# A change to a kernel

A Trainium2 kernel in raw Bass. Each change is traced through the code before it is run; then its result is given, and at the end why.

## The inputs

From the reference program:

~~~python
D_MODEL = 1024
BATCH = 1
SEQ = 512
DEPTH = 1
DEC_BATCH = 8
DEC_SEQ = 1
PAST_LEN = 2048
PAGE_SIZE = 128
HEAD_DIM = 64
GDN_HEADS = 8
FOX_HEADS = 8
GDN_WIDTH = GDN_HEADS * HEAD_DIM
FOX_WIDTH = FOX_HEADS * HEAD_DIM
MIX_WIDTH = GDN_WIDTH + FOX_WIDTH
CONV_WIDTH = 4
GDN_CHUNK = 64
FOX_BLOCK = 128
PROJ_SPLITS = (GDN_WIDTH, GDN_WIDTH, GDN_WIDTH, GDN_WIDTH, GDN_HEADS, GDN_HEADS, FOX_WIDTH, FOX_WIDTH, FOX_WIDTH, FOX_HEADS)
PROJ_WIDTH = 4 * GDN_WIDTH + 2 * GDN_HEADS + 3 * FOX_WIDTH + FOX_HEADS
PEER_HEADS = 8
N_KEYS = 128
N_EXPERTS = N_KEYS * N_KEYS
PEER_TOPK = 16
PEER_DK_HALF = 128
PEER_BLOCK = 256
N_MOD = 6
EPS = 1e-6
kernel_name = 'hymba_gdn_fox_peer_adaln_step'
~~~

The reference program's inputs, by name, type and shape:

~~~text
x_prompt: float32 [1, 512, 1024]
x_sample: float32 [8, 1, 1024]
cache_k: float32 [1, 160, 128, 8, 64]
cache_v: float32 [1, 160, 128, 8, 64]
cache_logf: float32 [1, 160, 128, 8]
state_conv: float32 [1, 8, 3, 1536]
state_delta: float32 [1, 8, 8, 64, 64]
page_table: int32 [8, 16]
c_prompt: float32 [1, 1024]
c_sample: float32 [8, 1024]
w_mod: float32 [1, 1024, 6144]
b_mod: float32 [1, 6144]
w_in: float32 [1, 1024, 3608]
conv_w: float32 [1, 4, 1536]
a_log: float32 [1, 8]
dt_bias: float32 [1, 8]
gdn_norm_w: float32 [1, 64]
fox_fb: float32 [1, 8]
w_out: float32 [1, 1024, 1024]
peer_wq: float32 [1, 1024, 2048]
peer_subkeys: float32 [1, 8, 2, 128, 128]
peer_u: float32 [1, 16384, 1024]
peer_v: float32 [1, 16384, 1024]
final_norm_w: float32 [1024]
~~~

## The kernel

This version passes the check below. Parts that the changes do not touch are left out, as marked.

~~~python
from contextlib import ExitStack
from dataclasses import dataclass
import concourse.bass as bass
from concourse import mybir
F32 = mybir.dt.float32
U32 = mybir.dt.uint32
I32 = mybir.dt.int32
ALU = mybir.AluOpType
ACT = mybir.ActivationFunctionType
AXX = mybir.AxisListType.X
P = 128
D_MODEL, SEQ, NB = 1024, 512, 8
HEADS, HD = 8, 64
WID = HEADS * HD
PAGES = 16
KT = D_MODEL // P
TILES = SEQ // P
TOK = SEQ + NB
CONV = 3 * WID
TAPS = 4
# ... lines 21 to 27 stand in the diff
GATES_W = 24
SLOTW = 536
LATE = 1
# ... lines 31 to 46 left out
def hybrid_decoder_step(nc, a, o):
    ctx = ExitStack()
    with ctx:
        sems = {}
        def S(name):
            if name not in sems:
                sems[name] = ctx.enter_context(nc.semaphore(name))
            return sems[name]
# ... lines 55 to 58 left out
        ident = sb("ident", [P, P])
        ones = sb("ones", [P, P])
        upper = sb("upper", [P, P])
        lower = sb("lower", [P, P])
# ... lines 63 to 65 left out
        small = sb("small", [P, 1024])
        RING = sb("RING", [P, 3, KT * SLOTW])
# ... lines 68 to 71 left out
        R2 = sb("R2", [P, 14700])
        banks = [ctx.enter_context(nc.psum_tensor(f"bank{i}", [P, 512], F32)) for i in range(8)]
        def part(_t, _at, _n, /, **dims):
            v = _t[:, _at:_at + _n]
            if not dims:
                return v
            names = list(dims)
            return v.rearrange(f"row ({' '.join(names)}) -> row {' '.join(names)}", **{k: dims[k] for k in names[1:]})
# ... lines 80 to 89 left out
        PS = R2[:, 2048:2048 + PROJ]
# ... lines 91 to 99 stand in the diff
        FQO = part(HFLAT, 2048, 2048, j=4, t=SEQ)
# ... lines 101 to 110 left out
        BATCH = [[part(R2, 4096 + b * 3584 + i * 512, 512, m=4, c=P) for i in range(7)] for b in range(2)]
# ... lines 112 to 130 left out
        SLOT2 = RING[:, 2, :]
        SC = part(SLOT2, 0, 1088, h=HEADS, b=NB, g=17)
        LG = SLOT2[:, 1088:2112]
        LP = part(SLOT2, 2112, 1024, h=HEADS, b=NB, g=PAGES)
# ... lines 135 to 223 left out
        LOGF = part(small, 380, 40, t=5, h=8)
# ... lines 225 to 238 left out
        SMX = small[:, 846:847]
# ... lines 240 to 245 stand in the diff
        NW = RQ64[:, 136:200]
# ... lines 247 to 256 stand in the diff
            return m[:, :].rearrange("p (o c) -> p o c", o=1).to_broadcast([P, 4, P])
        def fox_out(j):
            return (EX if j == 0 else FQ[:, j - 1, :]).rearrange("p (t c) -> p t c", t=TILES)
        samp_d = dram("samp_d", [NB, 6, 512])
        sgate_d = dram("sgate_d", [3, NB, 8])
# ... lines 262 to 271 left out
        def take_bank(job, pool):
            n = taken[pool]
            taken[pool] += 1
            size = len(pools[pool])
            b = pools[pool][n % size]
            if n >= size:
                nc.tensor.wait_ge(S(f"bank{b}_free"), n // size)
            job_of[job] = (b, n // size + 1)
            newest[0] = job
            return banks[b]
        def full_bank(eng, job):
            b, use = job_of[job]
            eng.wait_ge(S(f"bank{b}_full"), use)
            return banks[b]
        def job_done(eng, job):
            b, use = job_of[job]
            eng.wait_ge(S(f"bank{b}_full"), use)
        def job_read(eng, job):
            b, use = job_of[job]
            eng.wait_ge(S(f"bank{b}_free"), use)
        def full(job):
            return S(f"bank{job_of[job][0]}_full")
        def free(job):
            return S(f"bank{job_of[job][0]}_free")
# ... lines 296 to 301 left out
        before = [next((m for m in range(n - 1, -1, -1) if slot_of[m] == slot_of[n]), None) for n in range(len(chunks))]
# ... lines 303 to 312 left out
        FOX_STEPS = 34
        LEVELS_END = FOX_STEPS + 7 * LATE
        MOD_AT = (1, 4, 7, 10, 13, 16, 19, 22)
        KEYS_BEFORE = 19
# ... lines 317 to 323 stand in the diff
            return [bb for bb in range(NB) if value_turn(4 * bb + 3) + behind == z]
# ... lines 325 to 341 left out
        STEPS = 16
# ... lines 343 to 354 left out
        FIRST_EVENT = {1: 10, 2: 8, 3: 8}
# ... lines 356 to 358 left out
        for tile in range(1, TILES):
            slots = post_slots(tile)
            begin = delta_slots()
            at = FIRST_EVENT[tile] + len(begin)
# ... lines 363 to 389 left out
        def _(pe):
            def mm(out, lhsT, rhs, start=True, stop=True, sem=None, **k):
                i = nc.tensor.matmul(out, lhsT, rhs, start=start, stop=stop, **k)
                if sem is not None:
                    i.then_inc(sem, 1)
                return i
            def tr(out, in_, sem=None):
                n = in_.shape[0]
                i = nc.tensor.transpose(out, in_, ident[0:n, 0:n])
                if sem is not None:
                    i.then_inc(sem, 1)
# ... lines 401 to 445 left out
            def samples_out(name, w):
# ... lines 447 to 454 left out
            def narrow_out(name, w, cols, n_cols):
                b = take_bank(name, "D")
                for t in range(5):
                    n = P if t < 4 else NB
                    for k in range(KT):
                        last = t == 4 and k == KT - 1
# ... lines 461 to 467 left out
            pe.wait_ge(S("hT_ready"), 10)
# ... lines 469 to 474 stand in the diff
                    samples_out(name, w)
# ... lines 476 to 481 stand in the diff
            samples_out("gz", w)
            narrow_out("gab", w, slice(512, 512 + GATES_W), GATES_W)
# ... lines 484 to 489 left out
            def decay_sums():
# ... lines 491 to 494 left out
                mm(b[:, 32:64], ones[:, :], g32, sem=full("gsum"))
            def forget_rows(i):
                b = take_bank(("frow", i), "D")
                for t in range(i + 1):
                    at = b[0:8, t * P:(t + 1) * P]
# ... lines 500 to 505 stand in the diff
                for t in range(TILES):
                    tr(b[:, t * P:(t + 1) * P], CACT[:, cb % 2, t * P:(t + 1) * P], full(("cvT", cb)) if t == 3 else None)
            for g, name in enumerate(("gq", "gk", "gv")):
# ... lines 509 to 517 left out
                    decay_sums()
# ... lines 519 to 524 stand in the diff
                pe.wait_ge(S("tails"), 12)
                for q in range(3):
# ... lines 527 to 539 stand in the diff
                h, i = divmod(u, 4)
# ... lines 541 to 555 left out
            def fox_values(u):
                h, i = divmod(u, 4)
                job_read(pe, ("pT", u))
                b = take_bank(("fo", u), "D")
# ... lines 560 to 574 stand in the diff
                tr(b[0:64, 0:P], M64, full("smT"))
            def sample_max_spread():
                pe.wait_ge(S("sample_softmax"), 2)
                b = take_bank("smB", "D")
                mm(b[:, 0:64], ones[0:64, :], TDG[0:64, :], sem=full("smB"))
            def sample_sums():
                pe.wait_ge(S("sample_softmax"), 4)
                b = take_bank("ssum", "D")
                mm(b[:, 0:64], ones[:, :], M64, sem=full("ssum"))
            def head_weights(rows, bb, g):
                at = bb * 17 + g
                return SLOT2[rows, at:at + 31 * 34 + 1:34]
            def sample_values(n):
# ... lines 588 to 595 left out
                if q == 3:
                    pe.wait_ge(S(f"vnew_in{bb % 2}"), 16 * (bb // 2 + 1))
                    mm(b[0:32, :], head_weights(slice(0, 1), bb, 16), VNEW[:, (bb % 2) * 512:(bb % 2) * 512 + 512], False, True, full(("pv", bb)))
            def sample_turn(bb):
                job_read(pe, ("pv", bb))
# ... lines 601 to 612 stand in the diff
                if 1 <= u < 33:
# ... lines 614 to 634 left out
            def decay(i, hb):
                b = take_bank(("dec", i, hb), "D")
                for m, h in enumerate(range(hb, HEADS, 2)):
                    mm(b[:, m * P:(m + 1) * P], G[:, i, h:h + 1].to_broadcast([P, P]), upper[:, :],
                       sem=full(("dec", i, hb)) if m == 3 else None)
# ... lines 640 to 660 left out
                    mm(b[:, m * P:(m + 1) * P], M[:, m, :], X[:, m, :] if lv else ident[:, :], sem=full(("T", i, hb, lv)) if m == 3 else None)
            def correct(i, hb, lv, name):
                T, AT, AQ, X, Y, M0, M1 = delta(i).BATCH[hb]
# ... lines 664 to 702 left out
            def state_step(i):
                b = take_bank(("dS", i), "D")
                for j in range(4):
                    mm(b[:, j * P:(j + 1) * P], delta(i).kG[:, j * P:(j + 1) * P], delta(i).VN[:, 2 * j:2 * j + 2, :].rearrange("p h d -> p (h d)"),
                       sem=full(("dS", i)) if j == 3 else None)
# ... lines 708 to 718 left out
            def mix_part(t, c, w, ks, last=None):
                n = P if t < 4 else NB
                job = ("wo", c, t)
                if job not in job_of:
                    take_bank(job, "D")
                    first = ks[0]
                else:
                    first = None
                last = last or (last is None and t > 0 and ks[-1] == KT - 1)
# ... lines 728 to 893 left out
            def value_pair(g, n, s_):
# ... lines 895 to 897 left out
                first, last = h == 0 and s_ == 0, h == PH - 1 and s_ == STEPS - 2
# ... lines 899 to 940 left out
        def _(act):
# ... lines 942 to 972 left out
            def sample_rows(job, col, func, scale=1.0):
                b = full_bank(act, job)
                for g in range(4):
                    A(PS[0:NB, col + g * P:col + (g + 1) * P], b[32 * g:32 * g + NB, 0:P], func, scale=scale).then_inc(S("sample_cols"), 1)
                    cols_done[0] += 1
                act.wait_ge(S("sample_cols"), cols_done[0])
                act.sem_inc(free(job), 1)
# ... lines 980 to 1009 left out
            def conv_silu(cb):
# ... lines 1011 to 1013 left out
                A(CACT[:, cb % 2, :], CACC[:, cb % 2, :], ACT.Silu).then_inc(S("conv_act"), 1)
            for g, name in enumerate(("gq", "gk", "gv")):
                for j in range(4):
# ... lines 1017 to 1020 left out
                    A(CACC[:, cb % 2, :], b[:, :], ACT.Copy, scale=CW[:, 3, cb:cb + 1]).then_inc(S("conv_last_tap"), 1)
# ... lines 1022 to 1029 stand in the diff
                    A(small[:, 754:786], small[:, 754:786], ACT.Exp).then_inc(S("decays"), 1)
                    A(small[:, 722:754], small[:, 722:754], ACT.Exp).then_inc(S("decays"), 1)
                    act.wait_ge(S("forget_cleared"), 1)
                    for i in range(TILES):
                        b = full_bank(act, ("frow", i))
                        rows = slice(32 * i, 32 * i + 8)
                        if i:
                            A(FORGET[rows, 0:i * P], b[0:8, 0:i * P], ACT.Copy).then_inc(S("forget_cols"), 1)
                            act.wait_ge(S("forget_cols"), i)
                        A(FORGET[rows, i * P:(i + 1) * P], b[0:8, i * P:(i + 1) * P], ACT.Copy, scale=-1.0).then_inc(free(("frow", i)), 1)
            conv_silu(11)
            A(FQO[64:P, :, :], FQ[64:P, :, :], ACT.Copy).then_inc(S("odd_queries"), 1)
            act.sem_inc(S("sample_ready"), 1)
# ... lines 1043 to 1046 left out
            def roots(i):
                act.wait_ge(S("gdn_ss"), i + 1)
                A(RQ, RQ, ACT.Sqrt, bias=EPSB).then_inc(S("gdn_root"), 1)
            for u in range(32):
                w = P * (u % 4 + 1)
                b = full_bank(act, ("sc", u))
                act.wait_ge(S("fox_max"), u + 1)
# ... lines 1054 to 1063 stand in the diff
                    squares(0)
                if u == 31:
                    roots(0)
                if u == SRULE_AT[0] + 2:
# ... lines 1068 to 1075 stand in the diff
                A(HT[:, half * 4:half * 4 + 4, i * P:i * P + n], b[:, 0:4 * n].rearrange("p (k n) -> p k n", k=4),
                  ACT.Copy).then_inc(free(("oT", i, half)), 1)
            def out_roots(i):
                act.wait_ge(S("o_ss"), i + 1)
                A(RQO, RQO, ACT.Sqrt, scale=1.0 / HD, bias=EPSB).then_inc(S("o_root"), 1)
            def pair_turned(i, half):
                d = delta(i)
                for name, dst in ((("kb", d.TKB), ("qG", d.TQG))[:2 if i else 1] if half else (("q", d.TQ), ("k", d.TK))):
                    b = full_bank(act, ("t" + name, i))
                    A(dst, b[:, :].rearrange("p (j c) -> p j c", j=4), ACT.Copy).then_inc(free(("t" + name, i)), 1)
# ... lines 1086 to 1089 left out
            def solve_out(i, hb, lv):
# ... lines 1091 to 1093 left out
                A(delta(i).BATCH[hb][0], b[:, :].rearrange("p (m c) -> p m c", m=4), ACT.Copy,
                  scale=1.0 if i < LATE else -1.0).then_inc(free(("T", i, hb, lv)), 1)
# ... lines 1096 to 1281 left out
        def _(dve):
            V = nc.vector
            count = [0]
            def step(ins):
                count[0] += 1
                ins.then_inc(S("dve_steps"), 1)
            def settle():
                dve.wait_ge(S("dve_steps"), count[0])
# ... lines 1290 to 1360 left out
            def key_group(n):
                dve.wait_ge(S("kprod"), n + 1)
                V.tensor_reduce(SC[:, :, n // 4, (n % 4) * 4:(n % 4) * 4 + 4].rearrange("p h g -> p g h"),
# ... lines 1364 to 1371 stand in the diff
            job_read(dve, "gab")
# ... lines 1373 to 1403 left out
            for t0, n, tt in both:
                step(V.reciprocal(BETA[0:n, t0:t0 + tt, :], BETA[0:n, t0:t0 + tt, :]))
                step(V.scalar_tensor_tensor(G[0:n, t0:t0 + tt, :], G[0:n, t0:t0 + tt, :], -1.0,
# ... lines 1407 to 1412 stand in the diff
                V.tensor_copy(small[:, 722:754], b[:, 32:64]).then_inc(free("gsum"), 1)
                job_read(dve, "gsum")
                settle()
# ... lines 1416 to 1424 stand in the diff
                dve.wait_ge(S("conv_last_tap"), cb + 1)
# ... lines 1426 to 1432 left out
                dve.sem_inc(free(("cv", cb)), 1)
# ... lines 1434 to 1437 left out
            for cb in range(12):
                conv_block(cb)
                if cb >= 2:
# ... lines 1441 to 1446 stand in the diff
            conv_tokens(11)
            def tails_out():
                for q in range(3):
                    b = full_bank(dve, ("tail", q))
# ... lines 1451 to 1464 stand in the diff
                V.tensor_reduce(NM[:, u:u + 1], banks[job_of[("sc", u)][0]][:, 0:w], AXX, ALU.max, negate=True)\
# ... lines 1466 to 1486 left out
                V.tensor_reduce(SSM[SR, 2:4], t, AXX, ALU.add).then_inc(S("srule"), 1)
# ... lines 1488 to 1496 left out
                dve.sem_inc(S("srule"), 1)
# ... lines 1498 to 1511 left out
                    dve.sem_inc(S("srule"), 1)
            def srule_out():
# ... lines 1514 to 1518 left out
                V.tensor_reduce(SSM[SR, 2:3], t, AXX, ALU.add).then_inc(S("srule"), 1)
            def srule_gate():
                dve.wait_ge(S("srule_act"), 3)
                o_ = SV[SR, 4, :]
                step(V.reciprocal(SSM[SR, 4:5], SSM[SR, 4:5]))
                settle()
# ... lines 1525 to 1555 stand in the diff
                step(V.tensor_tensor(SC[:, :, :, 0:16], SC[:, :, :, 0:16],
                                     LNB.rearrange("p (b h o) -> p h b o", h=8, o=1).to_broadcast([P, 8, 8, 16]), ALU.add))
                settle()
                V.tensor_reduce(M64, flat(SC), AXX, ALU.max).then_inc(S("sample_softmax"), 1)
            def sample_max():
                b = full_bank(dve, "smT")
                V.tensor_reduce(SMX[0:64, :], b[0:64, 0:P], AXX, ALU.max).then_inc(free("smT"), 1)
                job_read(dve, "smT")
                V.tensor_scalar(TDG[0:64, :], ident[0:64, 0:64], SMX[0:64, :], None, ALU.mult).then_inc(S("sample_softmax"), 1)
            def sample_shift():
# ... lines 1566 to 1569 left out
            def sample_exp_sums():
                dve.wait_ge(S("sexp"), 1)
                V.tensor_reduce(M64, flat(SC), AXX, ALU.add).then_inc(S("sample_softmax"), 1)
            def sample_probs():
# ... lines 1574 to 1589 left out
            def norm_sums(i):
                v8 = conv_heads(i)[2]
                dve.wait_ge(S("gdn_sq"), i + 1)
                V.tensor_reduce(RQ, (SQ if i else SQ_FIRST).rearrange("p (n d) -> p n d", d=HD), AXX, ALU.add).then_inc(S("gdn_ss"), 1)
                step(V.tensor_tensor(v8, v8, wide(BETA[:, i, :], HD), ALU.mult))
            def norm_scale(i):
                q8, k8, _ = conv_heads(i)
                dve.wait_ge(S("gdn_root"), i + 1)
                step(V.reciprocal(RQ, RQ))
                settle()
                step(V.tensor_scalar(RQ[:, 0:8], RQ[:, 0:8], HD ** -0.5, None, ALU.mult))
                step(V.tensor_tensor(k8, k8, wide(RQ[:, 8:16], HD), ALU.mult))
                settle()
                step(V.tensor_tensor(q8, q8, wide(RQ[:, 0:8], HD), ALU.mult))
                settle()
                dve.sem_inc(S("normed"), 1)
# ... lines 1606 to 1613 stand in the diff
                      SRULE_AT[4] - 1: ((srule_sums, 3, 0), (srule_sums, 3, 1)), SRULE_AT[4]: ((srule_sums, 3, 2), (srule_sums, 3, 3))}
            def sample_heads_at(z):
                for bb in sample_at(z, 1):
                    sample_heads(bb)
# ... lines 1618 to 1623 stand in the diff
                if u < 32:
# ... lines 1625 to 1682 left out
            def decayed(i, hb):
                D, AT, AQ = delta(i).BATCH[hb][0:3]
# ... lines 1685 to 1692 left out
            def mask(i, hb, lv):
                AT, M = delta(i).BATCH[hb][1], delta(i).BATCH[hb][5 + lv % 2]
# ... lines 1695 to 1777 left out
                    V.scalar_tensor_tensor(h[:, cs], x[:, cs], r, b[:, :], ALU.mult, ALU.mult).then_inc(free(("scale", t, c)), 1)
# ... lines 1779 to 2011 left out
            def sample_sums():
# ... lines 2013 to 2089 left out
        def _(pool):
# ... lines 2091 to 2094 left out
            T = nc.gpsimd.tensor_tensor
            n = [0]
            def step(ins):
                n[0] += 1
                ins.then_inc(S("pool_steps"), 1)
                pool.wait_ge(S("pool_steps"), n[0])
            pool.wait_ge(S("tables_in"), 80)
            job_done(pool, last_job[2])
            nc.gpsimd.indirect_dma_start(LG, None, a["cache_logf"][0].rearrange("n p h -> n (p h)"),
                                         bass.IndirectOffsetOnAxis(ap=PTI, axis=0)).then_inc(S("logf_pages"), 16)
            def key_product(n):
                pages_ready(pool, n)
# ... lines 2107 to 2120 stand in the diff
            pool.wait_ge(S("kprod"), 32)
            nc.gpsimd.memset(FQO[0:64, :, :], 0.0).then_inc(S("fox_zero"), 1)
            pool.wait_ge(S("odd_queries"), 1)
# ... lines 2124 to 2132 stand in the diff
            for u in range(34):
                if u == SRULE_AT[1]:
                    pool.wait_ge(S("srule"), 2)
                    T(SSPV[SR].rearrange("p v k -> p k v"), SS0[SR], over_v(SV[SR, 1, :]), ALU.mult).then_inc(S("srule_pool"), 1)
                if u == SRULE_AT[2]:
                    pool.wait_ge(S("srule"), 3)
                    T(SSP[SR], over_v(SV[SR, 1, :]), over_k(SV[SR, 2, :]), ALU.mult).then_inc(S("srule_pool"), 1)
                if u == SRULE_AT[3]:
                    pool.wait_ge(S("srule"), 4)
                    T(SSPV[SR].rearrange("p v k -> p k v"), SS0[SR], over_v(SV[SR, 0, :]), ALU.mult).then_inc(S("srule_pool"), 1)
            def mask(i, hb, lv):
                AT, M = delta(i).BATCH[hb][1], delta(i).BATCH[hb][5 + lv % 2]
# ... lines 2145 to 2176 left out
        def _(sp):
            def load(dst, src, sem, **k):
                sp.dma_start(dst, src, **k).then_inc(S(sem), 16)
            stored = {}
            def store(dst, src, sem):
                sp.dma_start(dst, src, allow_slow_non_contiguous=src.shape[-1] == 1).then_inc(S(sem), 16)
                stored[sem] = stored.get(sem, 0) + 16
# ... lines 2184 to 2195 left out
            def mod_store(j):
                sp.wait_ge(S("mod_row"), 4 * (j + 1))
                for g in range(4):
                    at = j * 512 + g * P
# ... lines 2200 to 2215 left out
            load(BIAS[:, 0, :], a["dt_bias"].to_broadcast([P, 8]), "tables_in")
            load(BIAS[:, 1, :], a["fox_fb"].to_broadcast([P, 8]), "tables_in")
            load(BIAS[:, 2, :], a["a_log"].to_broadcast([P, 8]), "tables_in")
# ... lines 2219 to 2224 stand in the diff
                for g in range(4):
                    load(pages(m)[:, g, :], a[cache][0, bass.ds(numbers[g], 1)].rearrange("o p h d -> p (o h d)"), f"kv_in{buffer_of(m)}")
            def key_pages(n):
                numbers = page_numbers(n)
                b, q = divmod(n, 4)
                if q == 0:
                    if b >= 2:
                        sp.wait_ge(S("kprod"), 4 * (b - 1))
                    load(QB[:, b % 2, :], samp_d[b:b + 1, 4, :].to_broadcast([P, 512]), f"qb_in{b % 2}")
# ... lines 2234 to 2244 stand in the diff
                cache_group("cache_k", n, page_numbers(n))
            job_read(sp, ("fq", 4))
            store(samp_d[:, 4, :], PS[0:NB, COL_FQ:COL_FQ + 512], "samp_out")
            sp.wait_ge(S("samp_out"), 16)
# ... lines 2249 to 2275 left out
            chunk(10)
# ... lines 2277 to 2317 stand in the diff
                for sem in ("samp_out", "samples_out"):
                    sp.wait_ge(S(sem), stored[sem])
                sp.sem_inc(S("psbuf_free"), 1)
                load(SS0[0:64].rearrange("p k v -> p (k v)"), a["state_delta"][0].rearrange("b h k v -> (b h) (k v)"), "srule_in")
                for n in range(4):
                    load(SV[0:64, n, :], samp_d[:, n, :].rearrange(by_head, h=8), "srule_in")
                load(SSM[0:64, 0:1], sgate_d[0].rearrange("b (h o) -> b h o", o=1), "srule_in", allow_slow_non_contiguous=True)
                load(SSM[0:64, 1:2], sgate_d[1].rearrange("b (h o) -> b h o", o=1), "srule_in", allow_slow_non_contiguous=True)
                load(NW, a["gdn_norm_w"].to_broadcast([P, HD]), "srule_in")
            def value_pages(n):
# ... lines 2328 to 2335 left out
                if n >= 2:
                    cache_group("cache_v", 32 + n, numbers)
                if q == 0:
# ... lines 2339 to 2344 stand in the diff
                sp.wait_ge(S("normed"), t + 1)
                store(gt_d[t], GT[:, t, :], "spilled")
# ... lines 2347 to 2358 stand in the diff
                    load(OGS, samp_d[:, 5, :], "ogs_in")
# ... lines 2360 to 2362 left out
                if z == FOX_STEPS:
                    for sem in ("mod_out0", "mod_out1"):
                        sp.wait_ge(S(sem), 256)
                    sp.wait_ge(S("spilled"), 16 * (TILES - LATE))
# ... lines 2367 to 2465 left out
def kernel(**inputs):
# ... lines 2467 to 2473 left out
    laid = {name: value for name, value in inputs.items() if name not in split}
# ... lines 2475 to 2479 left out
        laid[name] = _np.stack([by_partition(w[:, n:n + 512]) for n in range(0, w.shape[1], 512)])
    w = _np.asarray(inputs["w_in"])[0]
    for name, lo, hi in (("gq", COL_Q, COL_K), ("gk", COL_K, COL_V), ("gv", COL_V, COL_Z),
                         ("fq", COL_FQ, COL_FK), ("fk", COL_FK, COL_FV), ("fv", COL_FV, COL_FF)):
        laid["w_" + name] = by_partition(w[:, lo:hi])
    laid["w_gz"] = by_partition(_np.concatenate([w[:, COL_Z:COL_FQ], w[:, COL_FF:PROJ]], axis=1))
# ... lines 2486 to 2491 stand in the diff
        ins[name] = nc.dram_tensor("in_" + name, v.shape, _mybir.dt.from_np(v.dtype), kind="ExternalInput").ap()
# ... lines 2493 to 2497 left out
~~~

## The check

Each version is built for the chip and then run in the instruction-level simulator with its race detector on. The run must end, and the outputs must be finite and agree with the reference within bounds. A version can fail by a data race, a semaphore race, a deadlock, NaN or inf, wrong values, a read of memory that it has not written, or a refusal by the build. The simulator fills memory that was never written with NaN and refuses most reads of bytes that still belong to an earlier tile. The race detector takes semaphore waits and drains, with what follows from them, as order. Queue order serves between TensorE's matmuls and transposes, except in the row-tile case below; on another engine it does not order a compute instruction's write after an earlier compute instruction's read, whatever the distance. It also counts as data races, when nothing orders them, two engines on one PSUM bank and 32-partition quadrant, reads included; two matmuls from different row tiles of one tiling mode into one bank and quadrant; and two Pool instructions in which different Q7 cores both read or both write the same 16 partitions, the cores being counted from each operand's start partition. A wait on an engine's compute instruction covers its earlier compute instructions. Most reads of SBUF or PSUM bytes last written under another tensor's name are refused, padding included.

## Change 1, to the kernel above

~~~diff
--- before.py
+++ after.py
@@ -21,7 +21,7 @@
 NEXP, NKEY, TOPK, PH = 16384, 128, 16, 8
 NEG = -1.0e30
 EPS = 1e-6
-SRULE_AT = (16, 19, 22, 25, 29)
+SRULE_AT = (7, 10, 13, 16, 20)
 COL_Q, COL_K, COL_V, COL_Z, COL_AB, COL_FQ, COL_FK, COL_FV = 0, 512, 1024, 1536, 2048, 2064, 2576, 3088
 COL_FF = 3600
 PROJ = 3608
@@ -91,9 +91,10 @@
         CACC = part(R2, 6144, 1024, n=2, c=512)
         CACT = part(R2, 7168, 1024, n=2, c=512)
         ints = R2[:, 7176:7688].bitcast(I32).rearrange("p (n c) -> p n c", n=4)
-        SCW = part(R2, 0, 2048, n=4, c=512)
-        SST = part(R2, 10760, 1536, n=3, c=512)
-        PSC = R2[:, 9224:9224 + CONV]
+        SCW = part(R2, 9216, 1536, j=TAPS, c=3 * P)
+        SST = part(R2, 10760, 1152, j=3, c=3 * P)
+        PSQ = part(R2, 8704, 384, n=3, c=P)
+        PSC = part(R2, 5696, 384, n=3, c=P)
         TAILO = R2[:, 6656:6656 + CONV]
         HFLAT = HT[:, :, :].rearrange("p k t -> p (k t)")
         PT = part(HFLAT, 1024, 1024, n=2, c=512)
@@ -240,6 +241,8 @@
         PTI = small[:, 834:835].bitcast(U32)
         SSM = small[:, 836:846]
         LNB = RQ64[:, 0:64]
+        NEW_LOGF = part(small, 896, 64, b=NB, h=8)[0:NB]
+        NEW_SCORE = part(small, 960, 64, h=8, b=NB)[0:NB]
         M64 = RQ64[:, 64:128]
         SN = RQ64[:, 128:136]
         OGS = MV[0:NB, 3, 512:1024]
@@ -247,10 +250,6 @@
         PTB = RQ64[0:1, 200:328].bitcast(I32)
         CWN = small[0:48, 896:1024]
         EPSB = small[:, 561:562]
-        def SRAW(g):
-            return PS[0:NB, g * 512:(g + 1) * 512]
-        def SCONV(g):
-            return PSC[0:NB, g * 512:(g + 1) * 512]
         def wide(v, n):
             return v.rearrange("p (m o) -> p m o", o=1).to_broadcast([v.shape[0], v.shape[1], n])
         def FOUR(m):
@@ -317,7 +316,7 @@
         def keys_at(cb):
             return range(KEYS_BEFORE + cb * (32 - KEYS_BEFORE) // 12, KEYS_BEFORE + (cb + 1) * (32 - KEYS_BEFORE) // 12)
         def value_turn(n):
-            return 18 + n if n < 16 else FOX_STEPS + (max(0, (n - 16) // 2 - 1) if LATE == 1 else (n - 16) * 7 * LATE // 16)
+            return 10 + n if n < 16 else FOX_STEPS + (max(0, (n - 16) // 2 - 1) if LATE == 1 else (n - 16) * 7 * LATE // 16)
         def values_at(z):
             return [n for n in range(32) if value_turn(n) == z]
         def sample_at(z, behind):
@@ -469,6 +468,23 @@
             samples_out("fq", ring_ready(pe, "fq"))
             samples_out("fv", w)
             last_job.append(newest[0])
+            def forget_turns():
+                pe.wait_ge(S("logf_pages"), 16)
+                for half in range(2):
+                    b = take_bank(("lp", half), "D")
+                    for m in range(4):
+                        h = half * 4 + m
+                        tr(b[:, m * P:(m + 1) * P], LG.rearrange("p (n h) -> p h n", h=HEADS)[:, h, :], full(("lp", half)) if m == 3 else None)
+            def forget_sums():
+                job_read(pe, ("lp", 0))
+                job_read(pe, ("lp", 1))
+                for half in range(2):
+                    rhs = SLOT2[:, 2112 + half * 512:2112 + half * 512 + 512]
+                    b = take_bank(("lsum", half), "D")
+                    mm(b[:, :], lower[:, :], rhs, sem=full(("lsum", half)))
+                    b = take_bank(("ltot", half), "D")
+                    mm(b[:, :], ones[:, :], rhs, sem=full(("ltot", half)))
+            forget_turns()
             for name in ("fq", "fk"):
                 w = ring_ready(pe, name)
                 if name == "fk":
@@ -476,6 +492,8 @@
                 for j in range(4):
                     project((name, j), "A", lambda k: w[:, k, j * P:(j + 1) * P], lambda k: HT[:, k, 0:SEQ])
                 last_job.append(newest[0])
+                if name == "fq":
+                    forget_sums()
             w = ring_ready(pe, "gz")
             for t in range(TILES):
                 tokens_out("gz", t, w)
@@ -500,6 +518,11 @@
                     mm(at, LOGF[:, t, :], upper[:, :] if t == i else lower[:, :], True, t >= i - 1, full(("frow", i)) if t == i else None)
                     for x in range(t + 1, i):
                         mm(at, LOGF[:, x, :], ones[:, :], False, x == i - 1)
+            def new_rows():
+                pe.wait_ge(S("new_rows"), 2)
+                b = take_bank("new", "D")
+                mm(b[:, 0:64], ones[0:NB, :], NEW_LOGF.rearrange("p b h -> p (b h)"))
+                mm(b[0:1, 64:128], ones[0:NB, 0:1], NEW_SCORE.rearrange("p h b -> p (h b)"), sem=full("new"))
             def conv_back(cb):
                 pe.wait_ge(S("conv_act"), cb + 1)
                 b = take_bank(("cvT", cb), "D")
@@ -519,6 +542,7 @@
                 if g == 1:
                     for i in range(TILES):
                         forget_rows(i)
+                    new_rows()
             conv_back(10)
             conv_back(11)
             def tail_turns():
@@ -527,13 +551,6 @@
                     b = take_bank(("tail", q), "D")
                     for j in range(4):
                         tr(b[0:3, j * P:(j + 1) * P], TAILI[:, q * 4 + j, :], full(("tail", q)) if j == 3 else None)
-            def forget_turns():
-                pe.wait_ge(S("logf_pages"), 16)
-                for half in range(2):
-                    b = take_bank(("lp", half), "D")
-                    for m in range(4):
-                        h = half * 4 + m
-                        tr(b[:, m * P:(m + 1) * P], LG.rearrange("p (n h) -> p h n", h=HEADS)[:, h, :], full(("lp", half)) if m == 3 else None)
             def head_of(h):
                 return slice((h % 2) * HD, (h % 2) * HD + HD), h // 2
             def fox_scores(u):
@@ -560,15 +577,6 @@
                 for k in range(i + 1):
                     mm(b[:, 0:HD], PT[:, u % 2, k * P:(k + 1) * P], VT[:, k, h * HD:(h + 1) * HD], k == 0, k == i,
                        full(("fo", u)) if k == i else None)
-            def forget_sums():
-                job_read(pe, ("lp", 0))
-                job_read(pe, ("lp", 1))
-                for half in range(2):
-                    rhs = SLOT2[:, 2112 + half * 512:2112 + half * 512 + 512]
-                    b = take_bank(("lsum", half), "D")
-                    mm(b[:, :], lower[:, :], rhs, sem=full(("lsum", half)))
-                    b = take_bank(("ltot", half), "D")
-                    mm(b[:, :], ones[:, :], rhs, sem=full(("ltot", half)))
             def sample_max_turn():
                 pe.wait_ge(S("sample_softmax"), 1)
                 b = take_bank("smT", "D")
@@ -601,12 +609,13 @@
                 b = take_bank(("pt", bb), "D")
                 for j in range(4):
                     mm(b[:, j:j + 1], VHEAD[:, bb % 2, j * P:(j + 1) * P], ones[:, 0:1], sem=full(("pt", bb)) if j == 3 else None)
-            steps = {0: tail_turns, 1: forget_turns, 3: forget_sums, 10: sample_max_turn, 12: sample_max_spread, 16: sample_sums}
+            steps = {1: sample_max_turn, 3: sample_max_spread, 7: sample_sums}
             def sample_turns(z):
                 for n in values_at(z):
                     sample_values(n)
                 for bb in sample_at(z, 2):
                     sample_turn(bb)
+            tail_turns()
             for u in range(FOX_STEPS):
                 if u < 32:
                     fox_scores(u)
@@ -1022,8 +1031,10 @@
                     A(TAILI[:, cb, :], b[:, 509:512], ACT.Copy).then_inc(S("tails"), 1)
                     if cb >= 1:
                         conv_silu(cb - 1)
-                sample_rows((name, 4), g * 512, ACT.Copy)
-                act.sem_inc(S("sample_raw"), 1)
+                b = full_bank(act, (name, 4))
+                A(PSQ[:, g, :], b[:, 0:P], ACT.Copy).then_inc(S("sample_raw"), 1)
+                act.wait_ge(S("sample_raw"), g + 1)
+                act.sem_inc(free((name, 4)), 1)
                 if g == 1:
                     act.wait_ge(S("gsums"), 1)
                     A(small[:, 690:722], small[:, 658:690], ACT.Exp).then_inc(S("decays"), 1)
@@ -1054,10 +1065,10 @@
                 if u >= 2:
                     job_done(act, ("pT", u - 2))
                 A(PR[:, u % 2, 0:w], b[:, 0:w], ACT.Exp, bias=NM[:, u:u + 1], accum_out=RS[:, u:u + 1]).then_inc(free(("sc", u)), 1)
-                if u == 12:
-                    act.wait_ge(S("sconv_done"), 3)
-                    A(PSC[0:NB, :], PSC[0:NB, :], ACT.Silu).then_inc(S("sconv_silu"), 1)
-                if u == 14:
+                if u == 2:
+                    act.wait_ge(S("sconv_done"), 1)
+                    A(PSC, PSC, ACT.Silu).then_inc(S("sconv_silu"), 1)
+                if u == 5:
                     act.wait_ge(S("sample_softmax"), 3)
                     A(SLOT2[:, 0:1088], SLOT2[:, 0:1088], ACT.Exp).then_inc(S("sexp"), 1)
                 if u == 28:
@@ -1068,8 +1079,9 @@
                     act.wait_ge(S("srule"), 1)
                     A(SSM[0:64, 4:6], SSM[0:64, 2:4], ACT.Sqrt, bias=EPSB[0:64, :]).then_inc(S("srule_act"), 1)
                     A(SSM[0:64, 6:7], SSM[0:64, 1:2], ACT.Exp).then_inc(S("srule_act"), 1)
-            act.wait_ge(S("srule"), 5)
-            A(SSM[0:64, 4:5], SSM[0:64, 2:3], ACT.Sqrt, scale=1.0 / HD, bias=EPSB[0:64, :]).then_inc(S("srule_act"), 1)
+                if u == SRULE_AT[4] + 2:
+                    act.wait_ge(S("srule"), 5)
+                    A(SSM[0:64, 4:5], SSM[0:64, 2:3], ACT.Sqrt, scale=1.0 / HD, bias=EPSB[0:64, :]).then_inc(S("srule_act"), 1)
             def out_turned(i, half):
                 n = P if i < 4 else NB
                 b = full_bank(act, ("oT", i, half))
@@ -1364,8 +1376,52 @@
                                 pages(n).rearrange("p g (h d) -> p g h d", d=HD), AXX, ALU.add).then_inc(S("kred"), 1)
             job_done(dve, last_job[2])
             V.memset(SC[:, :, :, 16], NEG).then_inc(S("scores_cleared"), 1)
+            flat = lambda v: v.rearrange("p h b g -> p (h b) g")
+            three = lambda v: v.rearrange("p (h d) -> p h d", h=8)
+            TP = LG.rearrange("p (h b g) -> p h b g", h=HEADS, b=NB)
+            def forget_turned():
+                for half in range(2):
+                    b = full_bank(dve, ("lp", half))
+                    V.tensor_copy(SLOT2[:, 2112 + half * 512:2624 + half * 512], b[:, :]).then_inc(free(("lp", half)), 1)
+            def forget_after():
+                for half in range(2):
+                    b = full_bank(dve, ("lsum", half))
+                    at = slice(2112 + half * 512, 2624 + half * 512)
+                    job_done(dve, ("ltot", half))
+                    V.tensor_copy(SLOT2[:, at], b[:, :]).then_inc(free(("lsum", half)), 1)
+                    b = full_bank(dve, ("ltot", half))
+                    V.tensor_copy(LG[:, half * 512:(half + 1) * 512], b[:, :]).then_inc(free(("ltot", half)), 1)
+                for half in range(2):
+                    job_read(dve, ("lsum", half))
+                    job_read(dve, ("ltot", half))
+            def forget_pages(last, first):
+                for g in range(last, first - 1, -1):
+                    settle()
+                    step(V.tensor_tensor(TP[:, :, :, g], TP[:, :, :, g], TP[:, :, :, g + 1], ALU.add))
+            def forget_total():
+                settle()
+                step(V.tensor_tensor(flat(LP[:, :, :, 0:15]), flat(LP[:, :, :, 0:15]), flat(TP[:, :, :, 1:16]), ALU.add))
+            def sample_taps():
+                dve.wait_ge(S("sconv_in"), 32)
+                step(V.tensor_tensor(SST, SST, SCW[:, 0:3, :], ALU.mult))
+                for j in (1, 2):
+                    settle()
+                    step(V.tensor_tensor(SST[:, 0, :], SST[:, 0, :], SST[:, j, :], ALU.add))
+            def new_scores():
+                dve.wait_ge(S("sample_cols"), 12)
+                T8 = CACT[0:NB, 0, :]
+                step(V.tensor_tensor(T8, PS[0:NB, COL_FQ:COL_FQ + 512], PS[0:NB, COL_FK:COL_FK + 512], ALU.mult))
+                settle()
+                step(V.tensor_reduce(SN[0:NB, :], T8.rearrange("p (h d) -> p h d", h=8), AXX, ALU.add))
+                settle()
+                V.tensor_tensor(NEW_SCORE, SN[0:NB, :].rearrange("p (h o) -> p h o", o=1).to_broadcast([NB, 8, NB]),
+                                ident[0:NB, 0:NB].rearrange("p (o b) -> p o b", o=1).to_broadcast([NB, 8, NB]), ALU.mult).then_inc(S("new_rows"), 1)
+            among_keys = {0: forget_turned, 4: sample_taps, 6: forget_after, 7: lambda: forget_pages(14, 12), 8: lambda: forget_pages(11, 9),
+                          9: lambda: forget_pages(8, 5), 10: lambda: forget_pages(4, 0), 11: forget_total, 14: new_scores}
             for n in range(KEYS_BEFORE - 1):
                 key_group(n)
+                if n in among_keys:
+                    among_keys[n]()
             b = full_bank(dve, "gab")
             step(V.tensor_copy(GATE[:, 0:4, :], b[:, 0:4 * GATES_W].rearrange("p (t h) -> p t h", h=GATES_W)))
             V.tensor_copy(GATE[0:NB, 4, :], b[0:NB, 4 * GATES_W:5 * GATES_W]).then_inc(free("gab"), 1)
@@ -1407,6 +1463,8 @@
                                             BIAS[0:n, 2:3, :].to_broadcast([n, tt, 8]), ALU.mult, ALU.mult))
             settle()
             dve.sem_inc(S("gates_ready"), 1)
+            V.tensor_tensor(NEW_LOGF, ident[0:NB, 0:NB].rearrange("p (b o) -> p b o", o=1).to_broadcast([NB, NB, 8]),
+                            LOGF[0:NB, 4:5, :].to_broadcast([NB, NB, 8]), ALU.mult).then_inc(S("new_rows"), 1)
             def decays_in():
                 b = full_bank(dve, "gsum")
                 step(V.tensor_copy(small[:, 658:690], b[:, 0:32]))
@@ -1416,9 +1474,6 @@
                 step(V.tensor_tensor(small[:, 754:786], small[:, 722:754], small[:, 658:690], ALU.subtract))
                 settle()
                 dve.sem_inc(S("gsums"), 1)
-            flat = lambda v: v.rearrange("p h b g -> p (h b) g")
-            three = lambda v: v.rearrange("p (h d) -> p h d", h=8)
-            TP = LG.rearrange("p (h b g) -> p h b g", h=HEADS, b=NB)
             def conv_block(cb):
                 b = full_bank(dve, ("cv", cb))
                 acc = CACC[:, cb % 2, :]
@@ -1441,6 +1496,12 @@
                     conv_tokens(cb - 2)
                 if cb == 4:
                     decays_in()
+                if cb == 9:
+                    b = full_bank(dve, "new")
+                    step(V.tensor_copy(LNB, b[:, 0:64]))
+                    dve.wait_ge(S("scores_cleared"), 1)
+                    V.tensor_copy(SC[0:1, :, :, 16], b[0:1, 64:128].rearrange("p (h b) -> p h b", h=8)).then_inc(free("new"), 1)
+                    job_read(dve, "new")
                 for n in keys_at(cb):
                     key_group(n)
             conv_tokens(10)
@@ -1451,14 +1512,14 @@
                     V.tensor_copy(TAILO[0:3, q * 512:(q + 1) * 512], b[0:3, :]).then_inc(S("tail_out"), 1)
                     dve.wait_ge(S("tail_out"), q + 1)
                     dve.sem_inc(free(("tail", q)), 1)
-            def new_scores():
-                dve.wait_ge(S("sample_ready"), 1)
-                T8 = CACC[0:NB, 0, :]
+            def write_decays():
                 dve.wait_ge(S("decays"), 3)
                 step(V.scalar_tensor_tensor(small[:, 786:818], small[:, 300:332], -1.0, small[:, 690:722], ALU.mult, ALU.mult))
-                step(V.tensor_tensor(T8, PS[0:NB, COL_FQ:COL_FQ + 512], PS[0:NB, COL_FK:COL_FK + 512], ALU.mult))
-                settle()
-                V.tensor_reduce(SN[0:NB, :], T8.rearrange("p (h d) -> p h d", h=8), AXX, ALU.add).then_inc(S("new_score"), 1)
+            def sample_conv():
+                dve.wait_ge(S("sample_raw"), 3)
+                step(V.tensor_tensor(PSC, PSQ, SCW[:, 3, :].rearrange("p (n c) -> p n c", n=3), ALU.mult))
+                settle()
+                V.tensor_tensor(PSC, PSC, SST[:, 0, :].rearrange("p (n c) -> p n c", n=3), ALU.add).then_inc(S("sconv_done"), 1)
             def fox_max(u):
                 w = P * (u % 4 + 1)
                 job_done(dve, ("sc", u))
@@ -1525,31 +1586,8 @@
                 step(V.scalar_tensor_tensor(o_, o_, SSM[SR, 4:5], NW[SR, :], ALU.mult, ALU.mult))
                 settle()
                 V.tensor_tensor(o_, o_, SV[SR, 3, :], ALU.mult).then_inc(S("srule"), 1)
-            def forget_turned():
-                for half in range(2):
-                    b = full_bank(dve, ("lp", half))
-                    V.tensor_copy(SLOT2[:, 2112 + half * 512:2624 + half * 512], b[:, :]).then_inc(free(("lp", half)), 1)
-            def forget_after():
-                for half in range(2):
-                    b = full_bank(dve, ("lsum", half))
-                    at = slice(2112 + half * 512, 2624 + half * 512)
-                    job_done(dve, ("ltot", half))
-                    V.tensor_copy(SLOT2[:, at], b[:, :]).then_inc(free(("lsum", half)), 1)
-                    b = full_bank(dve, ("ltot", half))
-                    V.tensor_copy(LG[:, half * 512:(half + 1) * 512], b[:, :]).then_inc(free(("ltot", half)), 1)
-                for half in range(2):
-                    job_read(dve, ("lsum", half))
-                    job_read(dve, ("ltot", half))
-            def forget_pages(last, first):
-                for g in range(last, first - 1, -1):
-                    settle()
-                    step(V.tensor_tensor(TP[:, :, :, g], TP[:, :, :, g], TP[:, :, :, g + 1], ALU.add))
-            def forget_total():
-                settle()
-                step(V.tensor_tensor(flat(LP[:, :, :, 0:15]), flat(LP[:, :, :, 0:15]), flat(TP[:, :, :, 1:16]), ALU.add))
             def sample_scores():
                 dve.wait_ge(S("kred"), 32)
-                dve.wait_ge(S("new_in"), 32)
                 settle()
                 step(V.tensor_tensor(flat(SC[:, :, :, 0:16]), flat(SC[:, :, :, 0:16]), flat(LP), ALU.add))
                 settle()
@@ -1606,8 +1644,8 @@
             def first_squares():
                 dve.wait_ge(S("psbuf_free"), 1)
                 dve.sem_inc(S("sq_free"), 1)
-            between = {0: tails_out, 1: forget_turned, 2: new_scores, 3: forget_after, 4: lambda: forget_pages(14, 12), 5: lambda: forget_pages(11, 9),
-                       6: lambda: forget_pages(8, 5), 7: lambda: forget_pages(4, 0), 8: forget_total, 9: sample_scores, 11: sample_max, 13: sample_shift, 15: sample_exp_sums, 17: sample_probs, 26: first_squares, 30: lambda: norm_sums(0), 32: srule_gate, 33: lambda: norm_scale(0)}
+            between = {0: sample_scores, 1: sample_conv, 2: sample_max, 3: write_decays, 4: sample_shift, 6: sample_exp_sums, 8: sample_probs,
+                       24: srule_gate, 26: first_squares, 30: lambda: norm_sums(0), 33: lambda: norm_scale(0)}
             between.update(zip(SRULE_AT, (srule_norms, srule_scale, srule_new, lambda: srule_state(3), srule_out)))
             pieces = {SRULE_AT[2] - 1: ((srule_sums, 1, 0), (srule_sums, 1, 1)), SRULE_AT[2]: ((srule_sums, 1, 2), (srule_sums, 1, 3)),
                       SRULE_AT[3] - 1: ((srule_state, 0), (srule_state, 1)), SRULE_AT[3]: ((srule_state, 2),),
@@ -1618,6 +1656,7 @@
             def sample_values_at(z):
                 for bb in sample_at(z, 3 if z < FOX_STEPS else 2):
                     sample_values(bb)
+            tails_out()
             for u in range(FOX_STEPS):
                 sample_heads_at(u)
                 sample_values_at(u)
@@ -2107,14 +2146,6 @@
                 pool.wait_ge(S(f"qb_in{n // 4 % 2}"), 16 * (n // 8 + 1))
                 k = pages(n)
                 T(k, k, QB[:, n // 4 % 2:n // 4 % 2 + 1, :].to_broadcast([P, 4, 512]), ALU.mult).then_inc(S("kprod"), 1)
-            def sample_conv(g):
-                pool.wait_ge(S("sconv_in"), 32 * (g + 1))
-                pool.wait_ge(S("sample_raw"), g + 1)
-                step(T(SCONV(g), SRAW(g), SCW[0:NB, 3, :], ALU.mult))
-                for j in range(3):
-                    step(T(SST[0:NB, j, :], SST[0:NB, j, :], SCW[0:NB, j, :], ALU.mult))
-                    step(T(SCONV(g), SCONV(g), SST[0:NB, j, :], ALU.add))
-                pool.sem_inc(S("sconv_done"), 1)
             for n_ in range(32):
                 key_product(n_)
             job_done(pool, ("gv", 4))
@@ -2124,9 +2155,6 @@
             pool.wait_ge(S("fox_zero"), 1)
             nc.gpsimd.memset(FQ[64:P, :, :], 0.0).then_inc(S("fox_zero"), 1)
             pool.wait_ge(S("fox_zero"), 2)
-            sample_conv(0)
-            sample_conv(1)
-            sample_conv(2)
             SR = slice(0, 64)
             over_v = lambda v: wide(v, HD)
             over_k = lambda v: v.rearrange("p (o d) -> p o d", o=1).to_broadcast([64, HD, HD])
@@ -2219,6 +2247,8 @@
             chunk(5)
             for t in range(2, 5):
                 x_load(t)
+            load(SST, a["state_conv_rows"], "sconv_in")
+            load(SCW, a["conv_w_rows"], "sconv_in")
             def page_numbers(n):
                 return [sp.value_load(PTB[0:1, 4 * n + g:4 * n + g + 1], min_val=0, max_val=a["cache_k"].shape[1] - 1) for g in range(4)]
             def cache_group(cache, m, numbers):
@@ -2234,11 +2264,6 @@
                 if group_before(n) is not None:
                     sp.wait_ge(S("kred"), group_before(n) + 1)
                 cache_group("cache_k", n, numbers)
-            def sconv_load(g):
-                if g:
-                    sp.wait_ge(S("sconv_done"), g)
-                load(SST[0:NB, :, :], a["state_conv"][0, :, :, g * 512:(g + 1) * 512], "sconv_in")
-                load(SCW[0:NB, :, :], a["conv_w"][:, :, g * 512:(g + 1) * 512].to_broadcast([NB, 4, 512]), "sconv_in")
             sp.wait_ge(S("tables_in"), 80)
             sp.wait_ge(S("h_ready"), 5)
             for n in range(3):
@@ -2277,41 +2302,27 @@
             for n in range(25, 32):
                 key_pages(n)
             sp.wait_ge(S("k_out"), 64)
-            sconv_load(0)
             chunk(11)
             chunk(12)
             sp.wait_ge(S("kred"), 32)
             bmod(4)
             bmod(5)
-            sconv_load(1)
+            for n in range(2):
+                cache_group("cache_v", 32 + n, page_numbers(n))
+            store(o["conv_sample"][0, :, 0:2], a["state_conv"][0, :, 1:3], "samples_out")
             sp.wait_ge(S("sample_raw"), 3)
-            store(o["conv_sample"][0, :, 0:2], a["state_conv"][0, :, 1:3], "samples_out")
-            store(o["conv_sample"][0, :, 2], PS[0:NB, 0:CONV], "samples_out")
-            sp.wait_ge(S("tail_out"), 3)
-            store(o["conv_prompt"][0, 0], TAILO[0:3, :], "samples_out")
+            for g in range(4):
+                store(o["conv_sample"][0, :, 2].rearrange("b (n g c) -> b n g c", n=3, g=4)[:, :, g, :], PSQ[32 * g:32 * g + NB], "samples_out")
             def next_mod(m):
                 mod_store(m)
                 if m + 2 < 12:
                     bmod(m + 2)
                 chunk(m + 9)
-            next_mod(4)
-            sp.wait_ge(S("new_score"), 1)
-            store(sgate_d[2], SN[0:NB, :], "samp_out")
-            for sem in ("samp_out", "samples_out"):
-                sp.wait_ge(S(sem), stored[sem])
-            load(LNB, o["logf_sample"][0, :, 0].rearrange("(o b) h -> o (b h)", o=1).to_broadcast([P, 64]), "new_in")
-            load(SC[0:1, :, :, 16], sgate_d[2:3].rearrange("o b h -> o h b"), "new_in", allow_slow_non_contiguous=True)
-            next_mod(5)
-            sconv_load(2)
-            for n in range(2):
-                cache_group("cache_v", 32 + n, page_numbers(n))
-            for m in range(6, 7):
-                next_mod(m)
             by_head = "b (h d) -> b h d"
             def sample_state_in():
                 sp.wait_ge(S("sconv_silu"), 1)
-                for n in range(3):
-                    store(samp_d[:, n, :], PSC[0:NB, n * 512:(n + 1) * 512], "samp_out")
+                for g in range(4):
+                    store(samp_d[:, 0:3, g * P:(g + 1) * P], PSC[32 * g:32 * g + NB], "samp_out")
                 store(samp_d[:, 3, :], PS[0:NB, COL_Z:COL_Z + 512], "samp_out")
                 store(sgate_d[0], BETA[0:NB, 4, :], "samp_out")
                 store(sgate_d[1], G[0:NB, 4, :], "samp_out")
@@ -2339,6 +2350,12 @@
                     if b >= 2:
                         job_done(sp, ("pv", b - 2))
                     load(VNEW[:, (b % 2) * 512:(b % 2) * 512 + 512], o["v_sample"][0, b:b + 1, 0].rearrange("b h d -> b (h d)"), f"vnew_in{b % 2}")
+            next_mod(4)
+            sp.wait_ge(S("tail_out"), 3)
+            store(o["conv_prompt"][0, 0], TAILO[0:3, :], "samples_out")
+            sample_state_in()
+            next_mod(5)
+            next_mod(6)
             for t in range(LATE, TILES):
                 store(gz_d[t], GZ[t], "spilled")
             def tokens_out(t):
@@ -2347,12 +2364,10 @@
             for z in range(LEVELS_END):
                 if z - 2 in MOD_AT[3:]:
                     next_mod(4 + MOD_AT.index(z - 2))
-                if z == 12:
-                    sample_state_in()
-                if z == 30:
+                if z == 22:
                     sp.wait_ge(S("srule"), 4)
                     store(o["delta_sample"][0].rearrange("b h k v -> (b h) (k v)"), SS0[0:64].rearrange("p k v -> p (k v)"), "srule_stored")
-                if z == 32:
+                if z == 26:
                     sp.wait_ge(S("srule"), 6)
                     store(samp_d[:, 5, :].rearrange(by_head, h=8), SV[0:64, 4, :], "srule_stored")
                     sp.wait_ge(S("srule_stored"), 32)
@@ -2486,6 +2501,12 @@
     bias = _np.zeros((4, 32, 12, P), _np.float32)
     bias[:, 0:9] = _np.asarray(inputs["b_mod"])[0].reshape(12, 4, P).transpose(1, 0, 2)[:, None]
     laid["b_mod"] = bias.reshape(P, 12 * P)
+    rows = _np.zeros((4, 32, 3, 3, P), _np.float32)
+    rows[:, 0:NB] = _np.asarray(inputs["state_conv"])[0].reshape(NB, 3, 3, 4, P).transpose(3, 0, 1, 2, 4)
+    laid["state_conv_rows"] = rows.reshape(P, 9 * P)
+    rows = _np.zeros((4, 32, TAPS, 3, P), _np.float32)
+    rows[:, 0:NB] = _np.asarray(inputs["conv_w"])[0].reshape(TAPS, 3, 4, P).transpose(2, 0, 1, 3)[:, None]
+    laid["conv_w_rows"] = rows.reshape(P, 3 * TAPS * P)
     for name, value in laid.items():
         v = _np.ascontiguousarray(value)
         arrays["in_" + name] = v
~~~

### Trace

1. The diff, in order.
- `SRULE_AT` moves to 7, 10, 13, 16, 20.
- `SCW`, `SST`, `PSQ`, `PSC` get new places in `R2`. `NEW_LOGF`, `NEW_SCORE` appear in `small`. `SRAW`, `SCONV` go.
- `value_turn` starts at 10.
- PE: `forget_turns` and `forget_sums` move before and inside the fq/fk loop. `new_rows` is new, `tail_turns` precedes the fox loop, and `steps` becomes 1, 3, 7.
- ACT: one 128-partition copy per q/k/v sample job goes to `PSQ`; SiLU at u=2, Exp at u=5, the last Sqrt at u=22.
- DVE: forget work, taps and new scores sit among the keys. `LNB` and the new score come from a bank at cb 9. `sample_conv` is now on DVE, and `between` is renumbered.
- Pool: `sample_conv` is removed.
- SP: `SST`/`SCW` are loaded once and early. `sample_state_in` precedes the z loop; stores come at z=22 and 26.
- Host: `state_conv_rows` and `conv_w_rows`.

2. Addresses in `R2`, in columns: `PS` 2048-5656, `PSC` 5696-6080, `CACC` 6144-7168, `CACT` 7168-8192, `PSQ` 8704-9088, `SCW` 9216-10752, `SST` 10760-11912. None of these overlap. `TAILO` 6656-8192 meets only the conv buffers. Does a hidden tenant share 8704-9088 or 9216-11912 early? The lines 80 to 89 and 101 to 110 are left out, so this stays open. `BATCH` reaches 4096-11264, but belongs to the later delta phase.

3. Row layouts. The state is reshaped to (8,3,3,4,128) and transposed to (4,8,3,3,128), so row 32g+b holds tap, n, c. The weights become (4,taps,3,128), broadcast over b. `SST` is [128,3,384] and its source [128,1152]. Would a DMA refuse differing shapes of equal count? `load(SV[0:64, n, :], samp_d[:, n, :].rearrange(by_head, h=8))` already pairs [64,64] with [8,8,64], so equal counts serve here. The loads bring `sconv_in` to 32, and `dve.wait_ge(S("sconv_in"), 32)` awaits both in full.

4. `A(PSQ[:, g, :], b[:, 0:P], ACT.Copy)` reads all 128 partitions, while the old code used rows 32g to 32g+7 only. Are the other rows NaN? The `lp`, `lsum` and `ltot` jobs now write six full [128,512] outputs into pool D before gq. If `samples_out` draws from D with at most six banks, the stale rows are finite. Its lines are left out, so the pool is not visible. `SCW` and `SST` are zero in those rows, giving zero after the multiply and add. `act.wait_ge(S("sample_raw"), g + 1)` precedes the free, so no bank is overwritten during the copy.

5. Does `forget_turns` wait on something behind itself? It needs `logf_pages`, and Pool issues that DMA after `job_done(pool, last_job[2])`. If `last_job` began with fv, index 2 would be fk and the kernel would hang. The SP numbering speaks otherwise: `next_mod(m)` loads chunk m+9 together with the bias of m+2, so mods 4 and 5 are chunks 11 and 12. The seven projections are 4 to 10 and mods 0 to 3 are chunks 0 to 3. Index 2 is then mod 2, already issued, provided those chunks append too (lines left out).

6. Forget chain. After key group 0 DVE copies `lp`; `forget_sums` waits for both reads. After group 6 DVE copies each `lsum` and `ltot`, then waits for its own four copies. Half 0 of the rhs is overwritten only after `job_done(dve, ("ltot", half))`, which covers the earlier `lsum` matmul. Each `forget_pages` step and `forget_total` begins with `settle()`. Trips g=14, mid 7 and last 0 each read g+1 after its completion. A cycle through an SP chunk load sitting before key group 6 cannot be checked, since lines 2249 to 2275 are left out.

7. `new_scores` runs after group 14. `sample_cols` 12 is fq, fv and fk at four each, with the q/k/v sample rows no longer counted. `T8` uses `CACT`, which ACT first fills once DVE has reached conv block 0, after these settled steps. `NEW_SCORE` is diagonal in b, so ones over eight rows gives score[h,b] on partition 0. `NEW_LOGF` likewise gives logf[b,h] on every partition, in `LNB`'s (b h) order. Is `LOGF` complete? `settle()` stands before `gates_ready`. `CWN` shares columns 896-1024; its PE reader lies in left-out lines, probably earlier than group 14.

8. `new_rows` waits 2, both increments being DVE's in order. Both matmuls start at row 0, so one row tile, on disjoint columns 0:64 and 64:128. The second `start` clears bits and not data, as the Trainium skill's PSUM page states, and nothing accumulates onto the first. DVE reads at cb 9, after `conv_tokens(7)`. Between "new" and that point the printed D work is `cvT` 6 and 7, so a pool of three or more does not wedge. `scores_cleared` orders the memset before the `SC` copy, and `job_read(dve, "new")` completes the copy.

9. Softmax chain: DVE 0 scores, PE 1, DVE 2, PE 3, DVE 4, ACT 5, DVE 6, PE 7, DVE 8, values at 10. Each wait points to an earlier or equal step, and sample counts 1 to 4 follow. `new_in` is gone with its loads. `kred` 32 is reached by the key groups before the loop.

10. Conv: DVE 1 waits `sample_raw` 3, settles, adds `SST`, then increments `sconv_done` once; ACT 2 waits 1. The `settle()` before the add also covers the taps. SP does `next_mod(4)` (PE mod at u=1), awaits `tail_out` 3, then `sconv_silu`. No cycle: ACT 2 needs nothing from those SP lines. `next_mod(6)` needs PE u=7, before the first value at u=10.

11. Delta rule: DVE keys 7, 10, 13, 16, 20 collide with none of 0, 1, 2, 3, 4, 6, 8, 24, 26, 30, 33. ACT 22 waits `srule` 5 from DVE 20, and DVE 24 waits `srule_act` 3. SP z=22 waits 4 and z=26 waits 6. `stored` counts the `TAILO` and four `PSQ` stores before `psbuf_free`, so `PS`, `PSQ` and `PSC` are drained first. Where `SS0`, `SV` and the Pool products lie is left out; their loads are now earlier, an open risk.

12. Values: bb=3 ends at 25, its heads at 26, PE turn at 27 and DVE at 28, all below 34. bb=4 ends at 34 and its turn is 36. No batch is skipped or doubled by the switch of `behind`.

13. Weighing: no printed line fails. The riskiest new access is the whole-bank read into `PSQ`, closed by the full-width `lp`, `lsum` and `ltot` writes if the samples use D. Next come the hidden tenants of `R2` and of the `SS0` memory, which would show as a data race. The forecast is a pass, with that reserve.

Verdict before the run: it passes the check (chance of passing: 66 in 100).

### Result

The version passed the check. It also gave the right result on a Trainium2 chip.

## Why change 1 passed

A near version failed with a data race:

~~~text
RaceCondition: Single-core race (core 0)
WRITE(R2) without proper synchronization with prior op READ(R2) that updates samples_out to 144, but this WRITE only waited on samples_out >= 128. The prior op is SDMA packets on HWDGE queue of SP (qSPDynamicHW) engines 0,1,2 (#220 on engine 0).
Prior Instruction I-19638 :  SP DMACopy wait:S[tail_out]>=3 out=[dt.float32@out_conv_prompt_set:[[1536, 3], [1, 1536]]] in=[dt.float32@R2_set+6656:[[14700, 3], [1, 1536]]] queue=qSPDynamicHW mode=Copy oob_is_err=True cce_op=AluOpType.bypass single_packet=False ant_dge_precooked=True  update:S[samples_out]+=16
[cut]
~~~

From that version to this one:

~~~diff
--- before.py
+++ after.py
@@ -610,5 +610,5 @@
                 for j in range(4):
                     mm(b[:, j:j + 1], VHEAD[:, bb % 2, j * P:(j + 1) * P], ones[:, 0:1], sem=full(("pt", bb)) if j == 3 else None)
-            steps = {1: sample_max_turn, 3: sample_max_spread, 5: tail_turns, 7: sample_sums}
+            steps = {1: sample_max_turn, 3: sample_max_spread, 7: sample_sums}
             def sample_turns(z):
                 for n in values_at(z):
@@ -616,4 +616,5 @@
                 for bb in sample_at(z, 2):
                     sample_turn(bb)
+            tail_turns()
             for u in range(FOX_STEPS):
                 if u < 32:
@@ -1644,5 +1645,5 @@
                 dve.wait_ge(S("psbuf_free"), 1)
                 dve.sem_inc(S("sq_free"), 1)
-            between = {0: sample_scores, 1: sample_conv, 2: sample_max, 3: write_decays, 4: sample_shift, 5: tails_out, 6: sample_exp_sums, 8: sample_probs,
+            between = {0: sample_scores, 1: sample_conv, 2: sample_max, 3: write_decays, 4: sample_shift, 6: sample_exp_sums, 8: sample_probs,
                        24: srule_gate, 26: first_squares, 30: lambda: norm_sums(0), 33: lambda: norm_scale(0)}
             between.update(zip(SRULE_AT, (srule_norms, srule_scale, srule_new, lambda: srule_state(3), srule_out)))
@@ -1656,4 +1657,5 @@
                 for bb in sample_at(z, 3 if z < FOX_STEPS else 2):
                     sample_values(bb)
+            tails_out()
             for u in range(FOX_STEPS):
                 sample_heads_at(u)
@@ -2350,8 +2352,8 @@
                     load(VNEW[:, (b % 2) * 512:(b % 2) * 512 + 512], o["v_sample"][0, b:b + 1, 0].rearrange("b h d -> b (h d)"), f"vnew_in{b % 2}")
             next_mod(4)
+            sp.wait_ge(S("tail_out"), 3)
+            store(o["conv_prompt"][0, 0], TAILO[0:3, :], "samples_out")
             sample_state_in()
             next_mod(5)
-            sp.wait_ge(S("tail_out"), 3)
-            store(o["conv_prompt"][0, 0], TAILO[0:3, :], "samples_out")
             next_mod(6)
             for t in range(LATE, TILES):
~~~

The easiest place to break was the lifetime of `TAILO`, columns 6656-8192 of `R2`, which the DMA to `out_conv_prompt` still reads after DVE has written it.

In `sample_state_in`, SP waits for `stored[sem]` on `samp_out` and `samples_out`, then increments `psbuf_free`. `stored` counts only stores that SP has already issued.

The near version called `sample_state_in()` first and issued `store(o["conv_prompt"][0, 0], TAILO[0:3, :], "samples_out")` after `next_mod(5)`. The wait therefore stood at 128, eight stores, and the tail store raised the count to 144. The message names exactly that: a write of `R2` that "only waited on samples_out >= 128" against the read at `R2_set+6656`.

Here the `tail_out` wait and the tail store precede `sample_state_in()`. It is the ninth store, so the wait is for 144 and `psbuf_free` covers the read.

The message cuts off before the writer. A later user released through SP's `srule_in` loads, which follow that wait, is likely: Pool's first product at `SRULE_AT[1]` writes `SSPV`, columns 4096 to 8192 of `R2`, which include all of `TAILO`.

The message supplies the deciding count. The Trainium skill's DMA page supplies the rule: only a full completion increment shows that a DMA has landed. A wait on that semaphore therefore shows that the store has landed only if its count includes the store.

The trace in hindsight. Step 11 holds the deciding fact: `stored` counts the `TAILO` store and the four `PSQ` stores before `psbuf_free`. It credits this with draining `PS`, `PSQ` and `PSC`, but does not name `TAILO` as the memory at risk, and step 13 ranks other accesses as riskiest.

Step 2 is false in "`TAILO` 6656-8192 meets only the conv buffers": `ints` at 7176-7688 and `BATCH` at 4096-11264 overlap it too. Step 13 is also wrong to call the read into `PSQ` a whole-bank read: `b[:, 0:P]` takes all 128 partitions but only 128 of the bank's 512 columns.

Steps 2, 4, 5, 6, 7 and 11 left doubts on omitted lines: tenants of `R2`, the pool of `samples_out`, `last_job`, the chunk order, the reader of `CWN`, and the place of `SS0`. The clean run shows that none of them fails the check, but not by which line.

To carry over. When a DMA store is moved around a wait whose target is a running count such as `stored[sem]`, recount the target at the wait and check that it includes every store still reading the memory being released.
